# A change to a kernel

A Trainium2 kernel in Tile. Each change is traced through the code before it is run; then its result is given, and at the end why.

## The inputs

From the reference program:

~~~python
D_MODEL = 1024
BATCH = 1
SEQ = 512
DEPTH = 2
DEC_BATCH = 8
DEC_SEQ = 1
PAST_LEN = 4096
PAGE_SIZE = 128
N_MIXERS = 2
N_HGRN = (DEPTH + 1) // 2
N_POOL = DEPTH // 2
HGRN_EXPAND = 128
HGRN_HEADS = D_MODEL // HGRN_EXPAND
HGRN_DK = HGRN_EXPAND
HGRN_DV = D_MODEL // HGRN_HEADS
HGRN_KTOT = HGRN_HEADS * HGRN_DK
HGRN_VTOT = HGRN_HEADS * HGRN_DV
HGRN_CHUNK = 32
POOL_WINDOWS = (2, 4, 8, 16)
POOL_GROUPS = len(POOL_WINDOWS)
POOL_GW = D_MODEL // POOL_GROUPS
POOL_HIST = max(POOL_WINDOWS) - 1
D_FF = 4 * D_MODEL
EPS = 1e-6
kernel_name = "hgrn2_pool_interleaved_decode_step"
_drawn_inputs = setup_inputs
def setup_inputs(seed: int = 0) -> dict:
    key = jax.random.key(seed)
    ks = jax.random.split(key, 20)
    nrm = lambda k, shape, s: jax.random.normal(k, shape, jnp.float32) * s
    gain = lambda k, shape: 1.0 + nrm(k, shape, 0.05)
    return {
        "x_prompt": nrm(ks[0], (BATCH, SEQ, D_MODEL), 1.0),
        "x_sample": nrm(ks[1], (DEC_BATCH, DEC_SEQ, D_MODEL), 1.0),
        "state_hgrn": nrm(ks[2], (N_HGRN, DEC_BATCH, HGRN_HEADS, HGRN_DK, HGRN_DV), 0.5),
        "state_pool": nrm(ks[3], (N_POOL, DEC_BATCH, POOL_HIST, D_MODEL), 1.0),
        "hgrn_norm": gain(ks[4], (N_HGRN, D_MODEL)),
        "hgrn_w_in": nrm(ks[5], (N_HGRN, D_MODEL, 2 * HGRN_KTOT + 2 * HGRN_VTOT), D_MODEL ** -0.5),
        "hgrn_lb": nrm(ks[6], (N_HGRN + 1, HGRN_KTOT), 0.1),
        "hgrn_onorm": gain(ks[7], (N_HGRN, HGRN_VTOT)),
        "hgrn_w_out": nrm(ks[8], (N_HGRN, HGRN_VTOT, D_MODEL), HGRN_VTOT ** -0.5),
        "pool_norm": gain(ks[9], (N_POOL, D_MODEL)),
        "pool_w": nrm(ks[10], (N_POOL, POOL_GROUPS, POOL_GW, POOL_GW), POOL_GW ** -0.5),
        "pool_scale": gain(ks[11], (N_POOL, D_MODEL)),
        "mlp_norm": gain(ks[12], (DEPTH, D_MODEL)),
        "mlp_up": nrm(ks[13], (DEPTH, D_MODEL, D_FF), D_MODEL ** -0.5),
        "mlp_down": nrm(ks[14], (DEPTH, D_FF, D_MODEL), D_FF ** -0.5),
        "final_norm": gain(ks[15], (D_MODEL,)),
    }
def setup_inputs(seed=0):
    import zlib
    import numpy as np
    out = dict(_drawn_inputs(seed))
    spreads = {}
    factors = {}
    for name, (base, spread) in spreads.items():
        noise = np.random.default_rng([zlib.crc32(name.encode()), seed]).standard_normal(out[name].shape)
        drawn = base * np.exp(spread * noise) if base else spread * noise
        out[name] = __import__('jax').numpy.asarray(drawn.astype(out[name].dtype))
    for name, factor in factors.items():
        out[name] = (out[name] * factor).astype(out[name].dtype)
    return out
~~~

## The kernel

This version passes the check below.

~~~python
from contextlib import ExitStack
import numpy as np
import concourse.bass as bass
import concourse.tile as tile
from concourse import mybir
F32 = mybir.dt.float32
F32R = mybir.dt.float32r
U8 = mybir.dt.uint8
AF = mybir.ActivationFunctionType
ALU = mybir.AluOpType
PSUM = bass.MemoryType.PSUM
P = 128
D = 1024
NT = D // P
L = 512
NB = 8
T = L + NB
HT = T // 2
H = 8
NJ = L // P
NS = NB + 1
FF = 4096
NF = FF // P
G = 8
GATED = 5
AGAIN = 3
SOON = 3
SUMS = 2
SLOTS = 24
EXTRA = 2
DEPTH = 2
FIRST_STEPS = (5, 2, 1, 1, 2, 3, 2, 2)
STEPS, LAST_STEPS = (4, 2, 1, 1, 2, 2, 3, 2), (3, 2, 2, 1, 1, 1, 2, 1)
SAMPLE, LAST_SAMPLE = (6, 3, 4, 1, 1), (5, 2, 3, 0, 1)
STATE = (7, 4)
EARLY = 2
WARM = 14
HIST = 15
EPS = 1e-6
QS = float(P) ** -0.5
WINS = (2, 4, 8, 16)
V_HN, V_LB0, V_LB1, V_ON, V_PN, V_PS, V_M0, V_M1, V_FN = (8 * i for i in range(9))
K_ID = 0
K_INV = K_ID + P
K_END = K_INV + 4 * 16
LEVELS = (1, 4, 16)
M_LEV = {b: 384 * i for i, b in enumerate(LEVELS)}
M_END = 384 * 3
def _constants():
    n = np.zeros((P, K_END), np.float32)
    n[:, K_ID:K_ID + P] = np.eye(P)
    for i, w in enumerate(WINS):
        n[:, K_INV + 16 * i:K_INV + 16 * i + 16] = 1.0 / np.minimum(w, np.arange(16) + 1)
    m = np.zeros((P, M_END), np.float32)
    s = np.arange(P)
    for b in LEVELS:
        blk = P // (4 * b)
        one = np.zeros((P, blk, 6, b), np.float32)
        for k in range(blk):
            for i, run in enumerate((0, 1, 2, 0, 1, 0)):
                one[(s // (4 * b) == k) & (s // b % 4 == run), k, i, :] = 1
        one = one.reshape(P, 192)
        m[:, M_LEV[b]:M_LEV[b] + 384] = np.concatenate([one, one], 1)
    return n, m
def _order():
    mlp0 = 4 * H + NT
    n = 2 * G * (NF // G)
    pool = mlp0 + n
    mlp1 = pool + 2
    down = pool - NT
    out = [(i, False) for i in range(down + 2)]
    out += [(pool + c, None) for c in range(2)]
    out += [(i, False) for i in range(down + 2, pool)]
    out += [(i, True) for i in range(down, down + AGAIN)]
    out += [(mlp1 + m, m > 2) for m in range(G)]
    out += [(mlp1 + G + m, True) for m in range(SOON)]
    out += [(mlp1 + m, m % 2 == 0) for m in range(G)]
    out += [(i, False) for i in range(mlp1 + G + SOON, mlp1 + n)]
    return out
class _Mix:
    def __init__(self):
        self.now = 0
        self.sides = []
        self.running = False
    def spawn(self, steps, delay=0):
        self.sides.append([self.now + delay, steps])
        if not self.running:
            self._run()
    def tick(self):
        self.now += 1
        self._run()
    def _run(self):
        self.running = True
        for side in list(self.sides):
            while side[0] <= self.now:
                try:
                    side[0] = self.now + next(side[1])
                except StopIteration:
                    self.sides.remove(side)
                    break
        self.running = False
    def drain(self):
        while self.sides:
            self.tick()
def _kernel(ctx, tc, wall, xT, vec, kst, msk, s0, hist, y_o, sp_o, ss_o, pp_o, ps_o):
    nc = tc.nc
    ctx.enter_context(tc.manual_schedule(engines={mybir.EngineType.PE}))
    cp = ctx.enter_context(tc.tile_pool(name="const", bufs=1))
    rp = ctx.enter_context(tc.tile_pool(name="raw", bufs=3))
    sp = ctx.enter_context(tc.tile_pool(name="slots", bufs=SLOTS))
    pa = ctx.enter_context(tc.tile_pool(name="pa", bufs=2, space=PSUM))
    pr = ctx.enter_context(tc.tile_pool(name="pr", bufs=4, space=PSUM))
    mix = _Mix()
    taken = [0]
    extra = []
    lent = []
    def slot(shape, name):
        if extra and name in ("wh", "wl"):
            lent.append(extra.pop()(shape, F32R, name="wx", bufs=EXTRA))
            return lent[-1]
        taken[0] += 1
        assert taken[0] <= SLOTS, (name, taken)
        return sp.tile(shape, F32R, name=name, tag="s", bufs=SLOTS)
    def give(n):
        taken[0] -= n
    def free(w):
        for t in w:
            i = next((i for i, e in enumerate(lent) if e is t), None)
            if i is None:
                give(1)
            else:
                lent.pop(i)
                extra.append(mp.tile)
    def pair(name):
        t = slot([P, 2, T], name)
        return t[:, 0, :], t[:, 1, :]
    order = _order()
    raw, ahead, halved = [], [], [0]
    depth = [DEPTH]
    def load():
        if order:
            i, engine = order.pop(0)
            w = rp.tile([P, NT, P], F32, name="w")
            nc.sync.dma_start(w, wall[i].rearrange("p (k m) -> p k m", m=P))
            raw.append((w, engine))
    pool_w = []
    def split():
        w, engine = raw.pop(0)
        if engine is None:
            wh, wl = (pp.tile([P, NT, P], F32R, name=n, bufs=2) for n in ("poolwh", "poolwl"))
        else:
            wh, wl = slot([P, NT, P], "wh"), slot([P, NT, P], "wl")
        ks = slice(0, NT // 2), slice(NT // 2, NT)
        def low(wait):
            for k in ks:
                yield wait
                (nc.gpsimd if engine else nc.vector).tensor_tensor(wl[:, k], w[:, k], wh[:, k], op=ALU.subtract)
            halved[0] -= 1
        halved[0] += 1
        for k in ks:
            nc.scalar.copy(wh[:, k], w[:, k])
        mix.spawn(low(1 if mix.now > 16 and not engine and mix.now < 230 else 0))
        (pool_w if engine is None else ahead).append((wh, wl))
    def top_up():
        while raw and len(ahead) < depth[0] and taken[0] + 2 <= SLOTS + len(extra):
            split()
        while order and len(raw) < 2 and len(raw) + halved[0] < 3:
            load()
    def weights():
        while not ahead:
            split()
        got = ahead.pop(0)
        top_up()
        return got
    def tick():
        top_up()
        mix.tick()
    vt = cp.tile([P, 72], F32, name="vt")
    kt = cp.tile([P, K_END], F32, name="kt")
    x = cp.tile([P, NT, T], F32, name="x")
    ident = kt[:, K_ID:K_ID + P]
    nc.sync.dma_start(vt, vec)
    load()
    for i in range(NT):
        nc.sync.dma_start(x[:, i, :], xT[:, i, :])
    load()
    mean_w = cp.tile([P, P], F32, name="mean_w")
    nc.vector.memset(mean_w, 1.0 / D)
    head_w = cp.tile([P, P], F32, name="head_w")
    nc.vector.memset(head_w, 1.0 / P)
    eps_t = cp.tile([P, 1], F32, name="eps_t")
    nc.vector.memset(eps_t, EPS)
    lb = cp.tile([P, 8], F32, name="lb")
    lb1 = cp.tile([P, 8], F32, name="lb1")
    nlb1 = cp.tile([P, 8], F32, name="nlb1")
    lmax = cp.tile([P, 8], F32, name="lmax")
    le = cp.tile([P, 2, 8], F32, name="le")
    lsum = cp.tile([P, 8], F32, name="lsum")
    nc.vector.tensor_tensor(lmax, vt[:, V_LB0:V_LB0 + 8], vt[:, V_LB1:V_LB1 + 8], op=ALU.max)
    for i in range(2):
        nc.vector.tensor_tensor(le[:, i, :], vt[:, V_LB0 + 8 * i:V_LB0 + 8 * i + 8], lmax, op=ALU.subtract)
    nc.scalar.activation(le, le, AF.Exp)
    nc.scalar.activation(lmax[:, 0:1], eps_t, AF.Sqrt)
    nc.vector.tensor_tensor(lsum, le[:, 0, :], le[:, 1, :], op=ALU.add)
    nc.vector.reciprocal(lsum, lsum)
    nc.vector.tensor_tensor(lb, le[:, 0, :], lsum, op=ALU.mult)
    nc.vector.tensor_scalar(lb1, lb, -1.0, 1.0, op0=ALU.mult, op1=ALU.add)
    nc.vector.tensor_scalar(nlb1, lb1, -1.0, None, op0=ALU.mult)
    split()
    def halves(t):
        return t.rearrange("p (h n) -> p h n", h=2)
    def span(h):
        return slice(0, T) if h is None else slice(h * HT, (h + 1) * HT)
    def wide(t, h):
        return halves(t) if h is None else t[:, span(h)]
    def mm3(out, lhs, rhs, first, last):
        for n, (a, b) in enumerate(((0, 0), (0, 1), (1, 0))):
            for o, r in zip(out, rhs):
                nc.tensor.matmul(o, lhs[a], r[b], start=first and n == 0, stop=last and n == 2)
    def product(w, u, h=None):
        if h is None:
            acc = pa.tile([P, 2, 512], F32, name="acc")
            out, hs, step = [acc[:, 0, :HT], acc[:, 1, :HT]], (0, 1), 2
        else:
            acc = pr.tile([P, 512], F32, name="pr")
            out, hs, step = [acc[:, :HT]], (h,), 4
        for k in range(NT):
            mm3(out, [p[:, k, :] for p in w], [[p[:, span(i)] for p in u[k]] for i in hs], k == 0, k == NT - 1)
            if (k + 1) % step == 0:
                tick()
        return acc[:, :, :HT] if h is None else acc[:, :HT]
    def use(u, h=None):
        w = weights()
        acc = product(w, u, h)
        free(w)
        return acc
    def split_norm(u, i, g, h=None):
        gc = vt[:, g + i:g + i + 1]
        s = span(h)
        nc.scalar.activation(u[0][:, s], x[:, i, s], AF.Identity, scale=gc)
        nc.vector.scalar_tensor_tensor(u[1][:, s], x[:, i, s], gc, u[0][:, s], op0=ALU.mult, op1=ALU.subtract)
    def squares(state, pool, i, h=None, add_engine=None, apart=False):
        s = span(h)
        if "sum" not in state:
            state["sum"] = pool.tile([P, T], F32, name="sqs", bufs=SUMS)
            state["begun"] = set()
        new = not state["begun"] & ({h, None} if h is not None else {0, 1, None})
        state["begun"].add(h)
        sq = state["sum"] if new else pool.tile([P, T], F32, name="sq", bufs=2)
        nc.scalar.activation(sq[:, s], x[:, i, s], AF.Square)
        if apart:
            state["last"] = sq
        elif not new:
            (add_engine or nc.vector).tensor_tensor(state["sum"][:, s], state["sum"][:, s], sq[:, s], op=ALU.add)
    def rstd(r, state, pool, hs=(0, 1)):
        for h in hs:
            s = span(h)
            ps = pr.tile([P, 512], F32, name="pr")
            last = state.pop("last", None)
            nc.tensor.matmul(ps[:, :HT], mean_w, state["sum"][:, s], start=True, stop=last is None)
            if last is not None:
                nc.tensor.matmul(ps[:, :HT], mean_w, last[:, s], start=False, stop=True)
            t = pool.tile([P, HT], F32, name="Y" if pool is hp else "rs", bufs=5 if pool is hp else 2)
            nc.scalar.activation(t, ps[:, :HT], AF.Sqrt, bias=eps_t)
            nc.vector.reciprocal(r[:, s], t)
        yield 0
    hctx = ExitStack()
    hp = hctx.enter_context(tc.tile_pool(name="h", bufs=1))
    warm = hp.tile([P, NJ, P], F32, name="oT")[:, 0, :]
    nc.gpsimd.memset(warm, 0.0)
    ps = pr.tile([P, 512], F32, name="pr")
    for i in range(WARM):
        nc.tensor.matmul(ps[:, :P], warm, warm, start=True, stop=True)
    held = ExitStack()
    held.enter_context(tc.manual_schedule(engines={mybir.EngineType.PE, mybir.EngineType.DVE}))
    uin, parts = [], []
    with tc.manual_schedule(engines={mybir.EngineType.Activation}):
        for i in range(NT):
            uin.append(pair("u"))
            split_norm(uin[i], i, V_HN)
        split()
        for i, (n, b) in enumerate((("og", 1), ("z", 2), ("z", 2), ("sg", 2), ("sg", 2), ("f", 1), ("k", 1), ("gs", 1))):
            t = hp.tile([P, T], F32, name=n, bufs=b)
            parts.append(t)
            if i % 4 == 3:
                nc.vector.tensor_tensor(t, x[:, i, :], x[:, i, :], op=ALU.mult)
            else:
                nc.scalar.activation(t, x[:, i, :], AF.Square)
            if i % 2:
                nc.vector.tensor_tensor(t, t, parts[i - 1], op=ALU.add)
    load()
    mt = hp.tile([P, M_END], U8, name="mt")
    nc.sync.dma_start(kt, kst)
    for c in range(0, M_END, 384):
        mf = hp.tile([P, 384], F32, name="W", bufs=2)
        nc.sync.dma_start(mf, msk[:, c:c + 384])
        nc.gpsimd.tensor_copy(mt[:, c:c + 384], mf)
    v8 = cp.tile([P, H, NB], F32, name="v8")
    osm, gs8, og8, sq8 = (hp.tile([P, H, NS], F32, name=n) for n in ("osm", "gs8", "og8", "sq8"))
    A = hp.tile([P, NJ, P], F32, name="A")
    nc.gpsimd.memset(A, 0.0)
    half_w = hp.tile([P, NJ], F32, name="half_w")
    nc.gpsimd.memset(half_w, -0.5)
    ones = hp.tile([P, 1], F32, name="ones")
    nc.gpsimd.memset(ones, 1.0)
    on = [None] * H
    normed, came, whole = [], [], set()
    r1 = hp.tile([P, T], F32, name="r1")
    first = []
    def project():
        acc = first.pop(0) if first else [use(uin)]
        z = hp.tile([P, T], F32, name="z", bufs=2)
        for h, a in zip((None,) if len(acc) == 1 else (0, 1), acc):
            nc.vector.tensor_tensor(wide(z, h), a, wide(r1, h), op=ALU.mult)
        return z
    def gate_key(h, c):
        fz = early_z.pop(0) if early_z else project()
        sg = hp.tile([P, T], F32, name="sg", bufs=2)
        nc.scalar.activation(sg, fz, AF.Sigmoid)
        f = hp.tile([P, T], F32, name="f")
        nc.vector.tensor_scalar(f, sg, lb1[:, h:h + 1], lb[:, h:h + 1], op0=ALU.mult, op1=ALU.add)
        k = hp.tile([P, T], F32, name="k")
        nc.scalar.activation(k, sg, AF.Identity, scale=nlb1[:, h:h + 1], bias=lb1[:, h:h + 1])
        c.update(f=f, k=k, Y=[k], R=[f])
    def decay_keys(c):
        for b in LEVELS:
            n = L // b
            R = c["R"][-1]
            R2 = hp.tile([P, n // 2], F32, name=f"R{2 * b}")
            R4 = hp.tile([P, n // 4], F32, name=f"R{4 * b}", bufs=2)
            Y2 = hp.tile([P, L], F32, name="Y", bufs=5)
            nc.vector.tensor_tensor(R2, R[:, 0:n:2], R[:, 1:n:2], op=ALU.mult)
            decay(Y2, c["Y"][-1], R, b, 0)
            decay(Y2, Y2, R2, 2 * b, 0)
            nc.vector.tensor_tensor(R4, R2[:, 0::2], R2[:, 1::2], op=ALU.mult)
            c["Y"].append(Y2)
            c["R"].append(R4)
            yield 1
        R = c["R"][-1]
        Y2 = hp.tile([P, L], F32, name="Y", bufs=5)
        decay(Y2, c["Y"][-1], R, 64, 0)
        c["Y"].append(Y2)
        c["R128"] = hp.tile([P, NJ], F32, name="R128", bufs=2)
        nc.vector.tensor_tensor(c["R128"], R[:, 0::2], R[:, 1::2], op=ALU.mult)
    def runs(t, b, s=2):
        return t[:, :L].rearrange("p (k s b) -> p k s b", s=s, b=b)
    def times(out, a, R):
        nc.vector.tensor_tensor(out, a, R.unsqueeze(len(out.shape) - 1).broadcast_to(out.shape), op=ALU.mult)
    def decay(out, X, R, b, side):
        a, o = runs(X, b), runs(out, b)
        times(o[:, :, side, :], a[:, :, side, :], R[:, 1 - side:L // b:2])
        if X is not out:
            nc.scalar.copy(o[:, :, 1 - side, :], a[:, :, 1 - side, :])
    def query(c):
        qz = early_z.pop(0) if early_z else project()
        qg = hp.tile([P, T], F32, name="sg", bufs=2)
        nc.scalar.activation(qg, qz, AF.Sigmoid)
        q = c["q"] = hp.tile([P, 1 + T], F32, name="q", bufs=2)
        nc.gpsimd.memset(q[:, 0:1], 0.0)
        nc.vector.scalar_tensor_tensor(q[:, 1:], qz, QS, qg, op0=ALU.mult, op1=ALU.mult)
        c["X"], c["W"] = [q], []
        moving(c, 0)
    def moving(c, lev):
        b = LEVELS[lev]
        n = L // b
        R = c["R"][lev][:, :n].rearrange("p (k s) -> p k s", s=4)
        X = runs(c["X"][-1], b, 4)
        W = hp.tile([P, n // 4, 6, b], F32, name="W", bufs=2)
        X4 = hp.tile([P, L], F32, name="X", bufs=4)
        Xo = runs(X4, b, 4)
        nc.scalar.copy(W[:, :, 0:3, :], X[:, :, 1:4, :])
        times(W[:, :, 4, :], X[:, :, 3, :], R[:, :, 2])
        times(W[:, :, 3::2, :], W[:, :, 1::3, :], R[:, :, 1:2].broadcast_to([P, n // 4, 2]))
        nc.scalar.copy(Xo[:, :, 0, :], X[:, :, 0, :])
        times(Xo[:, :, 1, :], X[:, :, 1, :], R[:, :, 0])
        times(Xo[:, :, 2:4, :], W[:, :, 3::2, :], R[:, :, 0:1].broadcast_to([P, n // 4, 2]))
        c["X"].append(X4)
        c["W"].append(W)
    def level(c, lev):
        b = LEVELS[lev]
        Y = c["Y"][lev]
        Wf = c["W"][lev].rearrange("p k s b -> p (k s b)")
        Av = A.rearrange("p j (k s b) -> p (j k) s b", s=4, b=b)
        kk = L // b // 8
        mv = mt[:, M_LEV[b]:M_LEV[b] + 384].rearrange("p (k s b) -> p k s b", s=6, b=b)
        for jj in range(2):
            ps = pr.tile([P, 512], F32, name="pr")
            for j in range(2):
                t0 = jj * 2 + j
                nc.tensor.matmul(ps[:, j * 192:(j + 1) * 192], Y[:, t0 * P:(t0 + 1) * P], Wf[:, t0 * 192:(t0 + 1) * 192], start=True, stop=True)
            pv = ps[:, :384].rearrange("p (k s b) -> p k s b", s=6, b=b)
            s = 0
            for d in range(1, 4):
                n = 4 - d
                nc.vector.copy_predicated(
                    Av[:, jj * kk:(jj + 1) * kk, d:4, :].rearrange("p k s b -> p k (s b)"),
                    mv[:, :, s:s + n, :].rearrange("p k s b -> p k (s b)"),
                    pv[:, :, s:s + n, :].rearrange("p k s b -> p k (s b)"))
                s += n
    outs, gates = {}, {}
    def recurrence(h, c):
        d = FIRST_STEPS if h == 0 else STEPS if h < H - 1 else LAST_STEPS
        yield 1
        moving(c, 1)
        yield d[0] - 1
        level(c, 0)
        moving(c, 2)
        X128 = hp.tile([P, L], F32, name="X", bufs=4)
        decay(X128, c["X"][-1], c["R"][-1], 64, 1)
        yield d[1]
        level(c, 1)
        yield d[2]
        level(c, 2)
        yield d[3]
        v = c["v"]
        vps = pr.tile([P, NJ, P], F32, name="pr")
        for j in range(NJ):
            nc.tensor.transpose(vps[:, j, :], v[:, j * P:(j + 1) * P], ident)
        vT = hp.tile([P, NJ, P], F32, name="vT")
        nc.scalar.copy(vT, vps)
        kps = pr.tile([P, NJ, P], F32, name="pr")
        for j in range(NJ):
            nc.tensor.transpose(kps[:, j, :], c["Y"][-1][:, j * P:(j + 1) * P], ident)
        kT = hp.tile([P, NJ, P], F32, name="kT")
        nc.scalar.copy(kT, kps)
        yield d[4]
        ups = pr.tile([P, NJ, P], F32, name="pr")
        for j in range(NJ):
            nc.tensor.matmul(ups[:, j, :], kT[:, j, :], vT[:, j, :], start=True, stop=True)
        S = hp.tile([P, NJ, P], F32, name="S")
        nc.scalar.copy(S[:, 0, :], ups[:, 0, :])
        for j in range(1, NJ):
            nc.vector.scalar_tensor_tensor(S[:, j, :], S[:, j - 1, :], c["R128"][:, j:j + 1], ups[:, j, :], op0=ALU.mult, op1=ALU.add)
        nc.sync.dma_start(sp_o[:, h, :], S[:, NJ - 1, :])
        ps = pr.tile([P, 512], F32, name="pr")
        X, Y = c["X"][3], c["Y"][3]
        for j in range(NJ):
            nc.tensor.matmul(ps[:64, j * 64:(j + 1) * 64], Y[:, j * P:j * P + 64], X[:, j * P + 64:(j + 1) * P], start=True, stop=True)
        nc.scalar.copy(A[:64, :, 64:], ps[:64, :256].rearrange("p (j t) -> p j t", t=64))
        yield d[5]
        ops = pr.tile([P, NJ, P], F32, name="pr")
        for j in range(NJ):
            nc.tensor.matmul(ops[:, j, :], A[:, j, :], vT[:, j, :], start=True, stop=j == 0)
            if j:
                nc.tensor.matmul(ops[:, j, :], X128[:, j * P:(j + 1) * P], S[:, j - 1, :], start=False, stop=True)
        late_ps = pr.tile([P, 512], F32, name="pr")
        nc.tensor.matmul(late_ps[:, 0:1], S[:, NJ - 1, :], c["q"][:, L:L + 1], start=True, stop=True)
        ss = hp.tile([P, NJ], F32, name="ss", bufs=2)
        oT = hp.tile([P, NJ, P], F32, name="oT")
        for j in range(NJ):
            nc.scalar.activation(oT[:, j, :], ops[:, j, :], AF.Square, accum_out=ss[:, j:j + 1])
        ms = hp.tile([P, NJ], F32, name="ms", bufs=2)
        nc.gpsimd.tensor_scalar(ms, ss, 1.0 / P, EPS, op0=ALU.mult, op1=ALU.add)
        rs = hp.tile([P, NJ], F32, name="rs4", bufs=2)
        nc.gpsimd.tensor_tensor(rs, ms, half_w, op=ALU.pow)
        yield d[6]
        nc.vector.tensor_copy(osm[:, h, 0:1], late_ps[:, 0:1])
        came.append(h)
        if len(came) == 2 * H:
            mix.spawn(late())
        for j in range(NJ):
            nc.scalar.activation(oT[:, j, :], ops[:, j, :], AF.Identity, scale=rs[:, j:j + 1])
        yield d[7]
        ps = pr.tile([P, NJ, P], F32, name="pr")
        for j in range(NJ):
            nc.tensor.transpose(ps[:, j, :], oT[:, j, :], ident)
        o = hp.tile([P, L], F32, name="o", bufs=2)
        nc.scalar.copy(o, ps.rearrange("p j t -> p (j t)"))
        outs[h] = o
        gated(h)
    def samples(h, c):
        NH = NB // 2
        d = LAST_SAMPLE if h == H - 1 else SAMPLE
        st = [hp.tile([P, NH, P + 1], F32, name="st", bufs=2) for _ in range(2)]
        for a in range(2):
            nc.sync.dma_start(st[a][:, :, :P], s0[:, h, a * NH:(a + 1) * NH])
        f, k, q = c["f"][:, L:], c["k"][:, L:], c["q"][:, L + 1:]
        fkq = hp.tile([P, 4, NB], F32, name="fkq")
        nc.gpsimd.tensor_tensor(fkq[:, 0, :], k, q, op=ALU.mult)
        nc.gpsimd.tensor_tensor(fkq[:, 1, :], f, q, op=ALU.mult)
        nc.gpsimd.tensor_copy(fkq[:, 2, :], f)
        nc.gpsimd.tensor_copy(fkq[:, 3, :], k)
        yield d[0]
        ps = pr.tile([P, 512], F32, name="pr")
        nc.tensor.transpose(ps[:3 * NB, :P], fkq[:, 1:4, :].rearrange("p n b -> p (n b)"), ident)
        nc.tensor.matmul(ps[:3 * NB, P:P + 1], fkq[:, 0:3, :].rearrange("p n b -> p (n b)"), ones, start=True, stop=True)
        rows = hp.tile([3 * NB, P + 1], F32, name="rows")
        nc.scalar.copy(rows, ps[:3 * NB, :P + 1])
        dr = tc.dram_tile([3 * NB, P + 1], F32, name=f"rows{h}")
        nc.sync.dma_start(dr, rows)
        drs.append(dr)
        tq = []
        for a in range(2):
            t = hp.tile([P, NH, P + 1], F32, name="bc", bufs=2)
            nc.sync.dma_start(t, dr[a * NH:(a + 1) * NH, :].unsqueeze(0).broadcast_to([P, NH, P + 1]))
            tq.append(t)
        yield d[1]
        for a in range(2):
            nc.gpsimd.tensor_copy(st[a][:, :, P:P + 1], c["v"][:, L + a * NH:L + (a + 1) * NH].unsqueeze(2))
        nc.gpsimd.tensor_copy(v8[:, h, :], c["v"][:, L:])
        yield d[2]
        for a in range(2):
            nc.vector.tensor_tensor(tq[a], tq[a], st[a], op=ALU.mult)
            yield d[3]
        yield d[4]
        for a in range(2):
            nc.vector.reduce_sum(osm[:, h, 1 + a * NH:1 + (a + 1) * NH], tq[a], axis=mybir.AxisListType.X)
        came.append(h)
        if len(came) == 2 * H:
            mix.spawn(late())
    drs = []
    def new_states():
        NH = NB // 2
        for h in range(H):
            for a in range(2):
                b = slice(a * NH, (a + 1) * NH)
                st = sn.tile([P, NH, P], F32, name="st", bufs=2)
                nc.sync.dma_start(st, s0[:, h, b])
                tf, tk = (sn.tile([P, NH, P], F32, name="bc", bufs=4) for _ in range(2))
                for n, t in ((1, tf), (2, tk)):
                    nc.sync.dma_start(t, drs[h][n * NB + a * NH:n * NB + (a + 1) * NH, :P].unsqueeze(0).broadcast_to([P, NH, P]))
                yield STATE[0]
                nc.gpsimd.tensor_tensor(st, st, tf, op=ALU.mult)
                nc.gpsimd.tensor_tensor(tk, tk, v8[:, h, b].unsqueeze(2).broadcast_to([P, NH, P]), op=ALU.mult)
                nc.gpsimd.tensor_tensor(st, st, tk, op=ALU.add)
                yield STATE[1]
                nc.sync.dma_start(ss_o[:, h, b], st)
        states.clear()
    def late():
        nc.vector.tensor_tensor(sq8, osm, osm, op=ALU.mult)
        yield 1
        n = H * NS
        ps = pr.tile([P, 512], F32, name="pr")
        nc.tensor.matmul(ps[:n, 0:1], sq8.rearrange("p h n -> p (h n)"), head_w[:, 0:1], start=True, stop=True)
        nr = hp.tile([n, 1], F32, name="nr")
        nc.vector.tensor_scalar(nr, ps[:n, 0:1], EPS, None, op0=ALU.add)
        nc.gpsimd.tensor_tensor(nr, nr, half_w[:n, 0:1], op=ALU.pow)
        yield 2
        nd = hp.tile([n, n], F32, name="nd")
        nc.vector.tensor_scalar(nd, ident[:n, :n], nr, float(P), op0=ALU.mult, op1=ALU.mult)
        nps = pr.tile([P, H, NS], F32, name="pr")
        nc.tensor.matmul(nps.rearrange("p h n -> p (h n)"), head_w[:n, :], nd, start=True, stop=True)
        nc.vector.tensor_tensor(og8, osm, nps, op=ALU.mult)
        normed.append(True)
        late_out(range(H))
    def late_out(hs):
        hs = [h for h in hs if normed and on[h] and h not in whole]
        whole.update(hs)
        for h in hs:
            nc.vector.tensor_tensor(og8[:, h, :], og8[:, h, :], gs8[:, h, :], op=ALU.mult)
        for h in hs:
            nc.scalar.copy(on[h][0][:, L - 1:], og8[:, h, :])
        for h in hs:
            nc.vector.tensor_tensor(on[h][1][:, L - 1:], og8[:, h, :], on[h][0][:, L - 1:], op=ALU.subtract)
    def gate(h):
        gz = project()
        gs = hp.tile([P, T], F32, name="gs")
        nc.scalar.activation(gs, gz, AF.Sigmoid)
        def rest():
            yield 1
            nc.vector.tensor_scalar(gs8[:, h, :], gs[:, L - 1:], vt[:, V_ON + h:V_ON + h + 1], None, op0=ALU.mult)
            gates[h] = gs
            gated(h)
        mix.spawn(rest())
    def gated(h):
        if h in gates and h in outs:
            mix.spawn(output(h))
    def output(h):
        og = hp.tile([P, T], F32, name="og")
        s = slice(0, L - 1)
        nc.vector.scalar_tensor_tensor(og[:, s], outs[h][:, 1:], vt[:, V_ON + h:V_ON + h + 1], gates[h][:, s], op0=ALU.mult, op1=ALU.mult)
        on[h] = pair("on")
        nc.scalar.copy(on[h][0][:, s], og[:, s])
        yield 1
        nc.vector.tensor_tensor(on[h][1][:, s], og[:, s], on[h][0][:, s], op=ALU.subtract)
        late_out([h])
    means = [pr.tile([P, 512], F32, name="pr") for _ in range(2)]
    def mean(i):
        for h in range(2):
            nc.tensor.matmul(means[h][:, :HT], mean_w, parts[i][:, span(h)], start=i == 1, stop=i == NT - 1)
    def means_in():
        for i in range(1, NT - 2, 2):
            mean(i)
            yield 1
        mean(NT - 1)
        for h in range(2):
            t = hp.tile([P, HT], F32, name="Y", bufs=5)
            nc.scalar.activation(t, means[h][:, :HT], AF.Sqrt, bias=eps_t)
            nc.vector.reciprocal(r1[:, span(h)], t)
    mix.spawn(means_in(), 5)
    first = [[use(uin)], [use(uin)]]
    w = weights()
    first.append([product(w, uin, h) for h in range(2)])
    free(w)
    early_z = [project() for _ in range(3)]
    for h in range(H):
        c = {}
        gate_key(h, c)
        if h:
            mix.spawn(decay_keys(c))
            query(c)
        else:
            query(c)
            mix.spawn(decay_keys(c))
        mix.spawn(recurrence(h, c))
        mix.spawn(samples(h, c), 1)
        c["v"] = early_z.pop(0) if early_z else project()
        if h < GATED:
            gate(h)
    for h in range(GATED, H):
        gate(h)
    mix.drain()
    held.close()
    give(NT)
    hctx.close()
    np_ = ctx.enter_context(tc.tile_pool(name="norm", bufs=1))
    def new_r():
        return np_.tile([P, T], F32, name="r2", bufs=2)
    u = []
    state = {}
    early = [weights() for _ in range(EARLY)]
    for h in range(2):
        for m, w in enumerate(early):
            nc.vector.tensor_tensor(x[:, m, span(h)], x[:, m, span(h)], product(w, on, h), op=ALU.add)
    for w in early:
        free(w)
    for m in range(NT):
        if m >= EARLY:
            acc = use(on)
            nc.vector.tensor_tensor(halves(x[:, m, :]), halves(x[:, m, :]), acc, op=ALU.add)
        u.append(pair("u"))
        split_norm(u[m], m, V_M0)
        squares(state, np_, m)
    give(H)
    r = new_r()
    mix.spawn(rstd(r, state, np_), 3)
    mp = ctx.enter_context(tc.tile_pool(name="m", bufs=2))
    extra += [mp.tile] * EXTRA
    sctx, steady = ExitStack(), ExitStack()
    sn = sctx.enter_context(tc.tile_pool(name="states", bufs=1))
    states = [True]
    mix.spawn(new_states(), 8)
    steady.enter_context(tc.manual_schedule(engines={mybir.EngineType.SP}))
    def mlp(u, r, after, full, apart=False, before_last=None):
        for g in range(NF // G):
            if g == NF // G - 1 and before_last:
                before_last()
            a = []
            def up_part(m, h):
                acc = use(u, h)
                def rest():
                    s = span(h)
                    if len(a) == m:
                        a.append(pair("a"))
                    t = mp.tile([P, T], F32, name="t")
                    nc.vector.scalar_tensor_tensor(wide(t, h), acc, 0.0, wide(r, h), op0=ALU.max, op1=ALU.mult)
                    nc.scalar.activation(t[:, s], t[:, s], AF.Square)
                    nc.scalar.copy(a[m][0][:, s], t[:, s])
                    nc.vector.tensor_tensor(a[m][1][:, s], t[:, s], a[m][0][:, s], op=ALU.subtract)
                return rest
            def down_part(m, w, h):
                acc = product(w, a, h)
                xs = wide(x[:, m, :], h)
                nc.vector.tensor_tensor(xs, xs, acc, op=ALU.add)
            soon = []
            if g == 0 and apart:
                for h in range(2):
                    rest = None
                    for m in range(G):
                        then = up_part(m, h)
                        if rest:
                            rest()
                        rest = then
                    rest()
                    for m in range(SOON if h == 0 else 0):
                        soon.append(weights())
                        down_part(m, soon[m], 0)
            else:
                for m in range(G):
                    up_part(m, None)()
            last = g == NF // G - 1
            if last:
                give(NT)
            for m in range(full if last else NT):
                w = soon[m] if m < len(soon) else weights()
                down_part(m, w, 1 if m < len(soon) else None)
                free(w)
                if last:
                    after(m, None)
            if last:
                kept = {}
                for m in range(full, NT):
                    w = weights()
                    down_part(m, w, 0)
                    if m < AGAIN:
                        free(w)
                    else:
                        kept[m] = w
                    after(m, 0)
                depth[0] = 1
                for m in [*range(AGAIN, NT), *range(full, AGAIN)]:
                    w = kept[m] if m in kept else weights()
                    down_part(m, w, 1)
                    free(w)
                    after(m, 1)
                    if m == NT - 1:
                        depth[0] = DEPTH
            give(G)
    E = HIST + HT
    ht = rp.tile([P, NT, HIST, NB], F32, name="w")
    nc.sync.dma_start(ht, hist)
    hsum = cp.tile([P, NT, NB], F32, name="hsum")
    pp = pe = ph = None
    def open_pool():
        nonlocal pp, pe, ph
        assert not states
        steady.close()
        sctx.close()
        pp = ctx.enter_context(tc.tile_pool(name="pool", bufs=1))
        pe = pp.tile([P, NT, HIST + T], F32, name="pe")
        nc.gpsimd.memset(pe[:, :, :HIST], 0.0)
        ph = pp.tile([P, NT, NB], F32, name="ph")
    for gi, w in enumerate(WINS):
        nc.vector.reduce_sum(hsum[:, 2 * gi:2 * gi + 2], ht[:, 2 * gi:2 * gi + 2, HIST - w + 1:, :].rearrange("p t j b -> p t b j"), axis=mybir.AxisListType.X)
    r_p = new_r()
    state_p, state_m, state_f = {}, {}, {}
    u1, zs = [], {}
    def unpooled(i, h):
        zh = pp.tile([P, HT + NB], F32R, name="zh", bufs=4)
        zl = pp.tile([P, HT + NB], F32R, name="zl", bufs=4)
        gc = vt[:, V_PN + i:V_PN + i + 1]
        nc.scalar.activation(zh[:, :HT], x[:, i, span(h)], AF.Identity, scale=gc)
        nc.vector.scalar_tensor_tensor(zl[:, :HT], x[:, i, span(h)], gc, zh[:, :HT], op0=ALU.mult, op1=ALU.subtract)
        if h == 1:
            nc.scalar.copy(zh[:, HT:], hsum[:, i, :])
            nc.vector.tensor_tensor(zl[:, HT:], hsum[:, i, :], zh[:, HT:], op=ALU.subtract)
        zs[i, h] = zh, zl
    def mapped(gi, h):
        n = HT + NB * h
        w = pool_w[gi // 2]
        acc = pa.tile([P, 2, 512], F32, name="acc")
        for m in range(2):
            for k in range(2):
                c = gi % 2 * 4 + m * 2 + k
                mm3([acc[:, m, :n]], [p[:, c, :] for p in w], [[p[:, :n] for p in zs[2 * gi + k, h]]], k == 0, k == 1)
        for m in range(2):
            i = 2 * gi + m
            sc = vt[:, V_PS + i:V_PS + i + 1]
            nc.scalar.activation(pe[:, i, HIST + h * HT:HIST + (h + 1) * HT], acc[:, m, :HT], AF.Identity, scale=sc)
            if h == 1:
                nc.scalar.activation(ph[:, i, :], acc[:, m, HT:n], AF.Identity, scale=sc)
        yield 0
    def windows(gi, h, n):
        w = WINS[gi]
        ii = slice(2 * gi, 2 * gi + 2)
        pg = pe[:, ii, h * HT:h * HT + E]
        xg = x[:, ii, span(h)]
        (nc.vector if h else nc.gpsimd).tensor_tensor(pg[:, :, HIST:], pg[:, :, HIST:], r_p[:, span(h)].unsqueeze(1).broadcast_to([P, 2, HT]), op=ALU.mult)
        nc.gpsimd.tensor_tensor(xg, xg, pg[:, :, HIST:], op=ALU.subtract)
        hi = E if h == 0 else HIST + L - HT
        s, d, b = pg, 1, HIST - (w - 1)
        while d < w:
            b += d
            s2 = pp.tile([P, 2, E], F32, name="s", bufs=3)
            nc.vector.tensor_tensor(s2[:, :, b:hi], s[:, :, b:hi], s[:, :, b - d:hi - d], op=ALU.add)
            s, d = s2, 2 * d
        c = w if h == 0 else 0
        nc.vector.scalar_tensor_tensor(xg[:, :, c:hi - HIST], s[:, :, HIST + c:hi], 1.0 / w, xg[:, :, c:hi - HIST], op0=ALU.mult, op1=ALU.add)
        t = pp.tile([P, 2, 16], F32, name="few", bufs=2)
        if h == 0:
            inv = kt[:, K_INV + 16 * gi:K_INV + 16 * gi + w].unsqueeze(1).broadcast_to([P, 2, w])
            nc.vector.tensor_tensor(t[:, :, :w], s[:, :, HIST:HIST + w], inv, op=ALU.mult)
            nc.vector.tensor_tensor(xg[:, :, :w], xg[:, :, :w], t[:, :, :w], op=ALU.add)
        else:
            nc.vector.tensor_tensor(t[:, :, :NB], pg[:, :, hi:], ph[:, ii, :], op=ALU.add)
            nc.vector.scalar_tensor_tensor(xg[:, :, L - HT:], t[:, :, :NB], 1.0 / w, xg[:, :, L - HT:], op0=ALU.mult, op1=ALU.add)
        for i in (2 * gi, 2 * gi + 1):
            if h == 0:
                u1.append(pair("u"))
            split_norm(u1[i], i, V_M1, h)
            squares(state_m, np_, i, h, add_engine=nc.gpsimd if h == 0 or n < 2 else nc.vector)
    def pool_states():
        n = HIST + NB
        tok = pp.tile([P, NT, n], F32, name="tok")
        nc.gpsimd.tensor_tensor(tok, x[:, :, L - HIST:], r_p[:, L - HIST:].unsqueeze(1).broadcast_to([P, NT, n]), op=ALU.mult)
        nc.gpsimd.tensor_tensor(tok, tok, vt[:, V_PN:V_PN + NT].unsqueeze(2).broadcast_to([P, NT, n]), op=ALU.mult)
        nc.sync.dma_start(pp_o, tok[:, :, :HIST])
        nc.sync.dma_start(ps_o[:, :, :HIST - 1, :], hist[:, :, 1:, :])
        nc.sync.dma_start(ps_o[:, :, HIST - 1, :], tok[:, :, HIST:])
    def pool_half(h):
        yield from rstd(r_p, state_p, np_, (h,))
        if h == 1:
            pool_states()
        for n, gi in enumerate((0, 1, 2, 3) if h == 0 else (2, 3, 0, 1)):
            yield 1 if n == 0 else 2
            windows(gi, h, n)
        if h == 0:
            r_m.append(new_r())
        mix.spawn(rstd(r_m[0], state_m, np_, (h,)), 8 if h == 0 else 14)
    done = [set(), set()]
    def after_mlp0(m, h):
        squares(state_p, np_, m, h, add_engine=nc.gpsimd)
        unpooled(m, h)
        done[h].add(m)
        if m ^ 1 in done[h]:
            mix.spawn(mapped(m // 2, h), 4)
        if len(done[h]) == NT:
            mix.spawn(pool_half(h), 3)
    r_m = []
    mlp(u, r, after_mlp0, 0, before_last=open_pool)
    r_f = new_r()
    def final(h):
        yield from rstd(r_f, state_f, np_, (h,))
        for i in range(NT):
            if h == 0:
                yield 1
            y = pe[:, i, h * HT:(h + 1) * HT]
            engine = nc.gpsimd if h == 1 and i % 3 == 2 else nc.vector
            engine.tensor_tensor(y, y, r_f[:, span(h)], op=ALU.mult)
            if i % 2:
                nc.sync.dma_start(y_o[:, i - 1:i + 1, span(h)], pe[:, i - 1:i + 1, h * HT:(h + 1) * HT])
    def after_mlp1(m, h):
        squares(state_f, np_, m, h, apart=h == 1 and m == NT - 1)
        s = span(h)
        nc.scalar.activation(pe[:, m, s], x[:, m, s], AF.Identity, scale=vt[:, V_FN + m:V_FN + m + 1])
        if m == NT - 1:
            mix.spawn(final(h), 3 if h == 0 else 0)
    mlp(u1, r_m[0], after_mlp1, AGAIN, True)
    mix.drain()
def _chunks(w_in, w_out, up, down, pool):
    out = []
    def cols(w, c):
        return w[:, c * P:(c + 1) * P].reshape(-1, P, P).transpose(1, 0, 2)
    for h in range(H):
        for part in (1, 0, 2):
            out.append(cols(w_in, part * H + h))
        if h < GATED:
            out.append(cols(w_in, 3 * H + h))
    for h in range(GATED, H):
        out.append(cols(w_in, 3 * H + h))
    for m in range(NT):
        out.append(cols(w_out, m))
    for layer in range(2):
        for g in range(NF // G):
            for m in range(G):
                out.append(cols(up[layer], g * G + m))
            for m in range(NT):
                out.append(cols(down[layer][g * G * P:(g + 1) * G * P], m))
        if layer == 0:
            t = pool.reshape(4, 2, P, 2, P).transpose(0, 3, 1, 2, 4).reshape(2, 8, P, P)
            out += [c.transpose(1, 0, 2) for c in t]
    return np.stack([c.reshape(P, D) for c in out])
def _columns(v):
    return np.asarray(v).reshape(-1, NT, P).transpose(2, 0, 1).reshape(P, -1)
def kernel(x_prompt, x_sample, state_hgrn, state_pool, hgrn_norm, hgrn_w_in, hgrn_lb, hgrn_onorm,
           hgrn_w_out, pool_norm, pool_w, pool_scale, mlp_norm, mlp_up, mlp_down, final_norm):
    import concourse.bacc as bacc
    from concourse.bass_utils import run_bass_kernel_spmd
    a = np.asarray
    x = np.concatenate([a(x_prompt)[0], a(x_sample)[:, 0]], 0)
    kst, msk = _constants()
    ins = {
        "wall": _chunks(a(hgrn_w_in)[0], a(hgrn_w_out)[0], a(mlp_up), a(mlp_down), a(pool_w)[0]),
        "xT": x.T.reshape(NT, P, T).transpose(1, 0, 2),
        "vec": np.concatenate([_columns(v) for v in (hgrn_norm, hgrn_lb, hgrn_onorm, pool_norm, pool_scale, mlp_norm, final_norm)], 1),
        "kst": kst,
        "msk": msk,
        "s0": a(state_hgrn)[0].transpose(3, 1, 0, 2),
        "hist": a(state_pool)[0].transpose(2, 1, 0).reshape(NT, P, HIST, NB).transpose(1, 0, 2, 3),
    }
    outs = {
        "y_o": (P, NT, T),
        "sp_o": (P, H, P),
        "ss_o": (P, H, NB, P),
        "pp_o": (P, NT, HIST),
        "ps_o": (P, NT, HIST, NB),
    }
    nc = bacc.Bacc("TRN2", target_bir_lowering=False, num_devices=1)
    ins = {n: np.ascontiguousarray(v) for n, v in ins.items()}
    args = [nc.dram_tensor(n, v.shape, mybir.dt.from_np(v.dtype), kind="ExternalInput").ap() for n, v in ins.items()]
    args += [nc.dram_tensor(n, s, F32, kind="ExternalOutput").ap() for n, s in outs.items()]
    with tile.TileContext(nc, schedule_with_timeline_sim=True) as tc:
        with ExitStack() as ctx:
            _kernel(ctx, tc, *args)
    got = run_bass_kernel_spmd(nc, [ins], core_ids=[0]).results[0]
    y = got["y_o"].transpose(1, 0, 2).reshape(D, T).T
    sp = got["sp_o"].transpose(1, 0, 2)[None, None]
    ss = got["ss_o"].transpose(2, 1, 3, 0)[None]
    pp = got["pp_o"].transpose(2, 1, 0).reshape(1, 1, HIST, D)
    ps = got["ps_o"].transpose(3, 2, 1, 0).reshape(1, NB, HIST, D)
    return tuple(np.ascontiguousarray(v) for v in (y[None, :L], y[L:, None], sp, ss, pp, ps))
~~~

## The check

Each version is built for the chip and then run in the instruction-level simulator with its race detector on. The run must end, and the outputs must be finite and agree with the reference within bounds. A version can fail by a data race, a semaphore race, a deadlock, NaN or inf, wrong values, a read of memory that it has not written, or a refusal by the build. The simulator fills memory that was never written with NaN and refuses most reads of bytes that still belong to an earlier tile. Tile gives a tile its slot at its first write; tiles of one tag take their slots in the order in which the code first writes them, while other ready work may be reordered; a deadlock over slots is found when the kernel is built.

## Change 1, to the kernel above

~~~diff
--- before.py
+++ after.py
@@ -29,9 +29,9 @@
 SLOTS = 24
 EXTRA = 2
 DEPTH = 2
-FIRST_STEPS = (5, 2, 1, 1, 2, 3, 2, 2)
-STEPS, LAST_STEPS = (4, 2, 1, 1, 2, 2, 3, 2), (3, 2, 2, 1, 1, 1, 2, 1)
-SAMPLE, LAST_SAMPLE = (6, 3, 4, 1, 1), (5, 2, 3, 0, 1)
+FIRST_STEPS = (6, 2, 2, 2, 2, 2, 3, 2)
+STEPS, LAST_STEPS = (6, 2, 2, 2, 2, 2, 3, 2), (3, 2, 2, 1, 1, 1, 2, 1)
+SAMPLE, LAST_SAMPLE = (4, 4, 4, 1, 1), (5, 2, 3, 0, 1)
 STATE = (7, 4)
 EARLY = 2
 WARM = 14
@@ -260,7 +260,7 @@
             nc.tensor.matmul(ps[:, :HT], mean_w, state["sum"][:, s], start=True, stop=last is None)
             if last is not None:
                 nc.tensor.matmul(ps[:, :HT], mean_w, last[:, s], start=False, stop=True)
-            t = pool.tile([P, HT], F32, name="Y" if pool is hp else "rs", bufs=5 if pool is hp else 2)
+            t = pool.tile([P, HT], F32, name="Y" if pool is hp else "rs", bufs=6 if pool is hp else 2)
             nc.scalar.activation(t, ps[:, :HT], AF.Sqrt, bias=eps_t)
             nc.vector.reciprocal(r[:, s], t)
         yield 0
@@ -272,14 +272,14 @@
     for i in range(WARM):
         nc.tensor.matmul(ps[:, :P], warm, warm, start=True, stop=True)
     held = ExitStack()
-    held.enter_context(tc.manual_schedule(engines={mybir.EngineType.PE, mybir.EngineType.DVE}))
+    held.enter_context(tc.manual_schedule(engines={mybir.EngineType.PE, mybir.EngineType.DVE, mybir.EngineType.Activation}))
     uin, parts = [], []
-    with tc.manual_schedule(engines={mybir.EngineType.Activation}):
+    if True:
         for i in range(NT):
             uin.append(pair("u"))
             split_norm(uin[i], i, V_HN)
         split()
-        for i, (n, b) in enumerate((("og", 1), ("z", 2), ("z", 2), ("sg", 2), ("sg", 2), ("f", 1), ("k", 1), ("gs", 1))):
+        for i, (n, b) in enumerate((("og", 1), ("z", 3), ("z", 3), ("sg", 2), ("sg", 2), ("f", 1), ("k", 1), ("gs", 1))):
             t = hp.tile([P, T], F32, name=n, bufs=b)
             parts.append(t)
             if i % 4 == 3:
@@ -309,7 +309,7 @@
     first = []
     def project():
         acc = first.pop(0) if first else [use(uin)]
-        z = hp.tile([P, T], F32, name="z", bufs=2)
+        z = hp.tile([P, T], F32, name="z", bufs=3)
         for h, a in zip((None,) if len(acc) == 1 else (0, 1), acc):
             nc.vector.tensor_tensor(wide(z, h), a, wide(r1, h), op=ALU.mult)
         return z
@@ -328,7 +328,7 @@
             R = c["R"][-1]
             R2 = hp.tile([P, n // 2], F32, name=f"R{2 * b}")
             R4 = hp.tile([P, n // 4], F32, name=f"R{4 * b}", bufs=2)
-            Y2 = hp.tile([P, L], F32, name="Y", bufs=5)
+            Y2 = hp.tile([P, L], F32, name="Y", bufs=6)
             nc.vector.tensor_tensor(R2, R[:, 0:n:2], R[:, 1:n:2], op=ALU.mult)
             decay(Y2, c["Y"][-1], R, b, 0)
             decay(Y2, Y2, R2, 2 * b, 0)
@@ -337,7 +337,7 @@
             c["R"].append(R4)
             yield 1
         R = c["R"][-1]
-        Y2 = hp.tile([P, L], F32, name="Y", bufs=5)
+        Y2 = hp.tile([P, L], F32, name="Y", bufs=6)
         decay(Y2, c["Y"][-1], R, 64, 0)
         c["Y"].append(Y2)
         c["R128"] = hp.tile([P, NJ], F32, name="R128", bufs=2)
@@ -584,7 +584,7 @@
             yield 1
         mean(NT - 1)
         for h in range(2):
-            t = hp.tile([P, HT], F32, name="Y", bufs=5)
+            t = hp.tile([P, HT], F32, name="Y", bufs=6)
             nc.scalar.activation(t, means[h][:, :HT], AF.Sqrt, bias=eps_t)
             nc.vector.reciprocal(r1[:, span(h)], t)
     mix.spawn(means_in(), 5)
~~~

### Trace

1. The hunks in order.
- `FIRST_STEPS`, `STEPS` and `SAMPLE` get new delays. They move when `recurrence` and `samples` emit code, and with it the emission order on every engine. `LAST_STEPS` and `LAST_SAMPLE` stay.
- In `rstd`, tag "Y" goes from 5 to 6 buffers.
- `held` adds Activation to PE and DVE as engines kept in program order, until `held.close()`. The inner Activation-only `with` becomes `if True:`.
- Tag "z" goes from 2 to 3 buffers, in `parts` and in `project`.
- "Y" goes to 6 in `decay_keys` (twice) and `means_in`.

2. Buffer counts: do all sites of a tag agree? "Y" has `rstd`, two in `decay_keys`, and `means_in`: all 6. "z" has the `parts` list and `project`: both 3. Growth is one [P, 512] and one [P, 520] fp32 tile, about 4 KiB a partition. The total cannot be formed reliably from the page, so no sum is made.

3. The tick clock. `use(uin)` has `h` None, so `step` is 2 and a project costs 4 ticks. The first three projects come from `first` and cost none. Let A0 be the tick at which the loop over heads begins. For head 0, `gate_key`, `query` and `c["v"]` all take from `early_z`, so `recurrence(0)` is spawned at A0. `gate(0)` ends at A0+4. Head 1 has f at A0+8, q at A0+12, v at A0+16 and `gate(1)` at A0+20. Gated heads cost 16 ticks; heads 5, 6 and 7 cost 12. With B as a head's start, `decay_keys` runs at B+4 to B+7 and the recurrence spawns at B+8.

4. "z" with Activation in order: does the third early z wait for a reader behind it? Two `parts` tiles and three z tiles share three slots. z0 takes the free slot; z1 and z2 take those of `parts[1]` and `parts[2]`. Their readers, `mean(1)` and the add at i=3, precede them in the code. With 2 buffers z2 would have needed the Sigmoid of `gate_key(0)`; the third buffer avoids that. Closed by `bufs=3`.

5. "Y" at the tight spacing of 12, heads 5 to 6. New `STEPS` puts level0 at B+14, level1 B+16, level2 B+18, the transposes B+20, ups B+22, ops B+24. The next head writes its Y tiles at B+16 to B+19. At B+19 the old Y[3] and Y[4] plus four new ones make six live. It fits exactly. Heads 0 to 1 give the same picture: level1 at A0+8, ups at A0+14, new Y at A0+8 to A0+11.

6. "W" (2) and "X" (4). W0 at B+8, W1 at B+9, and W2 at B+14 after `level(c, 0)` has read W0. The next head begins at B+20, after level2 at B+18. For X, X3 lives until B+22 and X128 until B+24; the next head's two at B+20 and B+21 make four. Tag "k" (1) is last read at B+14 and rewritten at B+16. All of these hold.

7. `samples`: is `c["v"]` set before its reader? The generator starts at spawn+1 and reads v after 4+4, at spawn+9; v is projected by spawn+4. The transposes in `recurrence` read v at spawn+12. Both are late enough. The "st" DMAs for the next head may wait on the old products, but those products depend only on earlier code.

8. Tag "gs" has one buffer, `gs = hp.tile([P, T], F32, name="gs")`, first written by `nc.scalar.activation(gs, gz, AF.Sigmoid)`. When is gs(0) last read? In `output(0)`, on DVE: `nc.vector.scalar_tensor_tensor(og[:, s], outs[h][:, 1:], ..., gates[h][:, s], ...)`. That needs `outs[0]`, which comes from `nc.scalar.copy(o, ps.rearrange(...))` at the end of `recurrence(0)`. The new `FIRST_STEPS` sums to 6+2+2+2+2+2+3+2 = 21, so that copy is emitted at A0+21 and `output(0)` no sooner.
   gs(1) is written in `gate(1)` at A0+20. Is that before the copy in Activation's code order? Yes, by one tick. Formerly the sum was 5+2+1+1+2+3+2+2 = 18, so the copy came at A0+18, ahead of A0+20, and Activation was not held there in any case.

9. Following this to its end: the Sigmoid for gs(1) needs the only "gs" slot. That slot is freed after the DVE read in `output(0)`. The DVE read needs o(0), written by an Activation copy that stands behind the Sigmoid in held order. Could the scheduler move the copy forward? `held` now names Activation and stays open until after `mix.drain()`, so the code's order is fixed. Could o(0) come another way? `outs[h] = o` is its only source. The cycle is Activation Sigmoid(1) → slot of gs(0) → DVE `output(0)` → Activation copy of o(0) → Sigmoid(1).

10. Other heads on "gs": steady recurrences end at B+29, with `output` by about B+30, and the next gate at spacing 16 is at B+32. Those hold; only heads 0 and 1 close a cycle.

11. The shared tile `A`, allocated once. `level` writes it and ops reads it. For heads 5 to 6, level0 of the next head is at 12+14 = B+26, after ops at B+24. For 6 to 7, `LAST_STEPS[0]` = 3 puts level0 of head 7 at 12+8+3 = B6+23, while ops of head 6 is now at 8+16 = B6+24 (formerly 8+12 = B6+20). The `copy_predicated` of head 7 therefore overwrites near-diagonal entries of A before head 6's matmul on A. This is a second fault, of wrong values, since Tile would keep that emission order.

12. "oT" at heads 6 to 7: head 6 transposes it at B6+29 and head 7 first writes it at 20+10 = B6+30. This holds. vT, kT and S are last read at B6+24, with S also read by an earlier-issued DMA; head 7 writes them from B6+28. These hold too.

13. Weighing. Two faults stand. The overwritten `A` would give finite wrong values for head 6, but only if the kernel ran. The cycle on the single "gs" slot is met at head 1, and a deadlock over slots is found at build time, before any value exists. It follows from the held order on every schedule. The forecast is a deadlock, with wrong values behind it.

Verdict before the run: it deadlocks (chance of passing: 4 in 100).

### Result

The version deadlocked.

~~~text
DeadlockException: Deadlock detected!
Tile st_1285 (needed by I-1287, InstDMACopy from kernel.py::476) is waiting for a slot of tag 'st' (without tag= or offset=, a tile's tag is its name) of pool 'h' (bufs=2); all of that tag's slots are held by st_808, st_809.
Tile q_1684 (needed by I-1685, InstMemset from kernel.py::359) is waiting for a slot of tag 'q' (without tag= or offset=, a tile's tag is its name) of pool 'h' (bufs=2); all of that tag's slots are held by q_1247, q_769.
Tile w_1128 (needed by I-1129, InstDMACopy from kernel.py::144) is waiting for a slot of tag 'w' (without tag= or offset=, a tile's tag is its name) of pool 'raw' (bufs=3); all of that tag's slots are held by w_1013, w_784, w_901.
Tile gs_1007 (needed by I-1008, InstActivation from kernel.py::558) is waiting for a slot of tag 'gs' (without tag= or offset=, a tile's tag is its name) of pool 'h' (bufs=1); all of that tag's slots are held by gs_534.
Tile pr_1101 (needed by I-1102, InstMatmult from kernel.py::423) is waiting for a slot of tag 'pr' (without tag= or offset=, a tile's tag is its name) of pool 'pr' (bufs=4); all of that tag's slots are held by pr_1028, pr_1052, pr_1058, pr_1094.
If the tiles on a line above must be live at the same time, raise bufs= for their tag or give some of them another tag.
  line 882, in kernel: with tile.TileContext(nc, schedule_with_timeline_sim=True) as tc:
~~~

## Trying a fix

Steps 8 and 9 found this fault: gs_1007, wanted by I-1008, is head 1's gate, and gs_534 is head 0's. Head 0's steps must total at most 19, so `output(0)` precedes that Sigmoid. Step 11's overwrite of `A` needs a later `LAST_STEPS`.

~~~diff
--- before.py
+++ after.py
@@ -30,6 +30,6 @@
 EXTRA = 2
 DEPTH = 2
-FIRST_STEPS = (6, 2, 2, 2, 2, 2, 3, 2)
-STEPS, LAST_STEPS = (6, 2, 2, 2, 2, 2, 3, 2), (3, 2, 2, 1, 1, 1, 2, 1)
+FIRST_STEPS = (6, 2, 2, 2, 1, 1, 3, 2)
+STEPS, LAST_STEPS = (6, 2, 2, 2, 2, 2, 3, 2), (5, 2, 2, 1, 1, 1, 2, 1)
 SAMPLE, LAST_SAMPLE = (4, 4, 4, 1, 1), (5, 2, 3, 0, 1)
 STATE = (7, 4)
~~~

Head 0's copy now comes at A0+19 and `output(0)` at A0+20, before the Sigmoid of `gate(1)`. Head 7's first `level` moves to B6+25, after head 6 reads `A` at B6+24. No buffer is added; a second "gs" would cost 2080 bytes in a nearly full SBUF. Head 7's `o` at B7+23 still follows `output(5)` at B7+18. What remains is a tight space total, or another held-order cycle. Chance of passing: 83 in 100.

The patched version passed the check.

The pass confirms that the "gs" cycle is gone; on a chip the patched version was not run. It cures the fault with Activation still held, but gives up two of the three ticks that the change had added to head 0's total. "must total at most 19" is too strict: at 20 the copy of `o` already precedes the Sigmoid; 19 puts the read first too. The `LAST_STEPS` line, two ticks later for head 7, was not tested alone.

## Why change 1 failed

The rule is in the task's terms for Tile and in the code: a single-buffer tag gives its slot up only after the old tile's last read, and an engine named in `held` cannot run a later copy ahead of a waiting write. Before the change, head 0's shorter total protected these lines.

The second rule concerns values: `A` is allocated once, so no slot wait separates heads, and the emission order alone must put a head's reads before the next head's `copy_predicated`.

On a chip. The build stops while the instructions are being ordered, so no program exists and nothing reaches a chip.

The trace in hindsight. The forecast of a deadlock was right. Steps 8 and 9 decided it.

One small slip, in step 12: "vT, kT and S are last read at B6+24"; `kT` is last read by the ups matmuls at B6+22.

The second fault, step 11, recounts correctly, but no run shows it alone. The patched version does not have it: `LAST_STEPS` now starts with 5, so head 7's level0 comes at 12+8+5 = B6+25, after head 6's read of `A` at B6+24.

The deadlock confirms the "gs" wait. The pass agrees with the fits found in steps 4 to 7, without testing any of them alone.

To carry over. When an engine is put under code order or emission delays are changed, add up the delays for each tag. Check that neither the last use of the tile whose slot is to be reused, nor anything that this use needs, stands behind the next tile's first write in a held engine's order or waits for something that does. Check the first pair of heads and the last pair on their own, since their spacing or delays differ.
